# A change to a kernel

A Trainium2 kernel in raw Bass. Each change is traced through the code before it is run; then its result is given, and at the end why.

## The inputs

From the reference program:

~~~python
D_MODEL = 2048
BATCH = 1
SEQ = 256
DEPTH = 1
MIX_WIDTH = D_MODEL
LRU_WIDTH = MIX_WIDTH // 2
GMLP_WIDTH = MIX_WIDTH - LRU_WIDTH
IN_WIDTH = 2 * LRU_WIDTH + 2 * GMLP_WIDTH
LRU_HEADS = 8
LRU_HEAD_DIM = LRU_WIDTH // LRU_HEADS
CONV_WIDTH = 4
CONV_LEFT = 2
LRU_C = 8.0
GMLP_HEADS = 8
GMLP_HEAD_DIM = GMLP_WIDTH // GMLP_HEADS
CHUNK = 128
PEER_HEADS = 8
PEER_KEYS = 128
PEER_EXPERTS = PEER_KEYS * PEER_KEYS
PEER_TOPK = 16
PEER_QDIM = 256
PEER_HALF = PEER_QDIM // 2
PEER_BLOCK = 128
EPS = 1e-6
PLE_DIM = 256
ATT_HEADS = 16
ATT_HD = 64
ATT_W = ATT_HEADS * ATT_HD
ROT_DIM = ATT_HD // 4
ROPE_THETA = 500000.0
DILATION_CFG = ((128, 1), (512, 4), (2048, 16))
HG_HEADS = 8
HG_DK = 128
HG_DV = 128
HG_W = HG_HEADS * HG_DV
HG_F = HG_HEADS * HG_DK
HG_CHUNK = 64
MIX_W = ATT_W + HG_W
SPLITS = (ATT_W, ATT_W, ATT_W, ATT_W,
          HG_F, HG_F, HG_F, HG_W, HG_W)
IN_W = sum(SPLITS)
SPLIT_IDX = [int(i) for i in np.cumsum(SPLITS)[:-1]]
NEG = -1e30
def setup_inputs(seed=0):
    out = dict(first_inputs(seed))
    for name, value in second_inputs(seed + 1).items():
        if name != "x":
            out[name + "_2"] = value
    return out
def setup_inputs(seed=0):
    import zlib
    import numpy as np
    out = dict(_drawn_inputs(seed))
    spreads = {}
    factors = {'lru_b_a': 31.37,
     'lru_b_x': 19.708,
     'gmlp_ln_g': 13.705,
     'gmlp_ln_b': 13.761,
     'lb_fwd_2': 8.0,
     'lb_bwd_2': 8.0,
     'ffn_norm_g': 8.926,
     'gmlp_b_s': 2.744}
    for name, (base, spread) in spreads.items():
        noise = np.random.default_rng([zlib.crc32(name.encode()), seed]).standard_normal(out[name].shape)
        drawn = base * np.exp(spread * noise) if base else spread * noise
        out[name] = __import__('jax').numpy.asarray(drawn.astype(out[name].dtype))
    for name, factor in factors.items():
        out[name] = (out[name] * factor).astype(out[name].dtype)
    return out
~~~

## The kernel

This version passes the check below. Parts that the changes do not touch are left out, as marked.

~~~python
from contextlib import ExitStack
import numpy as np
import concourse.bass as bass
from concourse import mybir
F32 = mybir.dt.float32
F32R = mybir.dt.float32r
I32 = mybir.dt.int32
U32 = mybir.dt.uint32
ALU = mybir.AluOpType
ACT = mybir.ActivationFunctionType
AX_X = mybir.AxisListType.X
P = 128
D = 2048
T = 256
TT = T // P
KC = D // P
NB = 512
KU = KC // 4
EPS = 1e-6
LRU = 1024
# ... lines 21 to 24 left out
CHUNK = 32
NCH = T // CHUNK
# ... lines 27 to 32 left out
C_IDENT = 0
# ... lines 34 to 60 left out
B_LBF, B_LBB, B_PRE, B_HG = 0, 16, 32, 48
B_ROWS = 49
def build(nc, x, mix_norm_g, w_in, conv_w, conv_b, lru_w_a, lru_b_a, lru_w_x, lru_b_x, lru_lambda,
# ... lines 64 to 67 left out
    with ctx:
        def sbuf(name, words, dtype=F32):
            return ctx.enter_context(nc.sbuf_tensor(name, [P, words], dtype))
        sems = {}
        def sem(name):
            if name not in sems:
                sems[name] = ctx.enter_context(nc.semaphore(name))
            return sems[name]
        h_t = sbuf("residual", TT * D)
        h = h_t[:, :].rearrange("p (a d) -> p a d", a=TT)
        act_hi = ctx.enter_context(nc.sbuf_tensor("act_hi", [P, KC, T], F32R))[:, :, :]
        act_lo = ctx.enter_context(nc.sbuf_tensor("act_lo", [P, KC, T], F32R))[:, :, :]
        w_raw = [ctx.enter_context(nc.sbuf_tensor(f"w_raw{s}", [P, KU, NB], F32)) for s in range(4)]
# ... lines 81 to 84 left out
        colsB = sbuf("colsB", B_ROWS)
        stat = sbuf("stat", 64)
        area_t = sbuf("area", 22830)
        vec_t = sbuf("vectors", 2 * P + 128)
        def area(at, *dims, dtype=F32):
            n = int(np.prod(dims))
            v = area_t[:, at:at + n]
            if dtype != F32:
                v = v.bitcast(dtype)
            if len(dims) == 2:
                v = v.rearrange("p (a b) -> p a b", a=dims[0])
            if len(dims) == 3:
                v = v.rearrange("p (a b c) -> p a b c", a=dims[0], b=dims[1])
            if len(dims) == 4:
                v = v.rearrange("p (a b c d) -> p a b c d", a=dims[0], b=dims[1], c=dims[2])
            return v
        bank_t = ctx.enter_context(nc.psum_tensor("banks", [P, 4, 512], F32))
        bank = [bank_t[:, s, :] for s in range(4)]
        pair = [bank_t[:, 2 * j:2 * j + 2, :] for j in range(2)]
        aux_t = ctx.enter_context(nc.psum_tensor("aux", [P, 4, 512], F32))
        aux = [aux_t[:, s, :] for s in range(4)]
        ident = cst[:, C_IDENT:C_IDENT + P]
        chained = {}
        def link(engine, instruction):
            name = f"{engine.engine.name}_own"
            chained[name] = chained.get(name, 0) + 1
            instruction.then_inc(sem(name), 1)
            engine.wait_ge(sem(name), chained[name])
# ... lines 113 to 116 left out
        pair_free = [sem(f"pair_free{j}") for j in range(2)]
        turns = {}
# ... lines 119 to 124 left out
        def load_block(sp, w, turn, j, col, units=range(4)):
# ... lines 126 to 130 left out
        def load_first(sp, w, name, units=range(4)):
            load_block(sp, w, turns[name][0], 0, 0, units)
# ... lines 133 to 209 left out
        def transpose_tokens(pe, src, ready, before, groups=4):
            for a in range(TT):
                pe.wait_ge(sem(ready), a + 1)
                for q in range(groups):
# ... lines 214 to 219 left out
                    last.then_inc(sem("tokens_transposed"), 1)
        def round_transposed(act, before, groups=4):
            for j in range(TT * groups):
                a, q = j // groups, j % groups
                act.wait_ge(sem("tokens_transposed"), before + j + 1)
                nc.scalar.activation(act_hi[:, 4 * q:4 * q + 4, a * P:a * P + P], aux[j % 4].rearrange("p (c t) -> p c t", c=4),
                                     ACT.Copy).then_inc(sem("tokens_rounded"), 1)
        def subtract_transposed(dve, before, groups=4):
            for j in range(TT * groups):
                a, q = j // groups, j % groups
# ... lines 230 to 246 stand in the diff
            link(dve, nc.vector.reciprocal(stat[:, 32 + n:34 + n], stat[:, 16 + n:18 + n]))
        def rms_col(n, a):
            return stat[:, 32 + n + a:33 + n + a]
# ... lines 250 to 253 left out
        gv = area(6144, TT, LRU)
# ... lines 255 to 268 left out
        with nc.Block() as block:
            @block.sync
            def _(sp):
                sp.dma_start(h, x[0].rearrange("(a p) d -> p a d", p=P)).then_inc(sem("x_loaded"), 16)
                sp.dma_start(mix_row, mix_norm_g.broadcast_to([P, D])).then_inc(sem("mix_row_loaded"), 16)
                load_first(sp, w_in, "in")
                load_rest(sp, w_in, "in")
                load_first(sp, w_out, "out")
            @block.gpsimd
            def _(pool):
                nc.gpsimd.memset(xrp[:, :, 0:2], 0.0).then_inc(sem("padded"), 1)
                nc.gpsimd.memset(xrp[:, :, T + 2:T + 3], 0.0).then_inc(sem("padded"), 1)
                subtract_all(pool, "in")
            @block.scalar
            def _(act):
                def load(dst, src, name):
                    act.dma_start(dst, src).then_inc(sem(name), 16)
                load(cst[:, :], constants, "cst_loaded")
                for which, row, src in (
# ... lines 288 to 297 left out
                    (1, B_HG, g_hg_2),
                ):
                    load(vecs[row:row + src.shape[0], which, :], src, "vecs_loaded")
                for g, w in ((0, lru_w_a), (1, lru_w_x)):
# ... lines 302 to 308 stand in the diff
                def read_product(turn, j, dst, func):
                    product_done(act, turn, j)
                    src = pair[j] if dst.shape[1] == TT else pair[j].rearrange("p b (c t) -> p (b c) t", c=2)
                    nc.scalar.activation(dst, src, func).then_inc(pair_free[j], 1)
# ... lines 313 to 323 left out
                def sigmoids(d):
# ... lines 325 to 333 left out
                    for hd in range(8):
                        nc.scalar.activation(rT[:, hd, :], rT[:, hd, :], ACT.Tanh,
                                             scale=lam[:, 7, 8 * d + hd:8 * d + hd + 1]).then_inc(sem("tanh_ready"), 1)
# ... lines 337 to 365 left out
                nc.scalar.activation(act_hi[:, 0:8, :], hsum, ACT.Copy).then_inc(sem("mix_rounded"), 1)
                for j in range(4):
                    act.wait_ge(sem("gmlp_mixed"), j + 1)
                    nc.scalar.activation(act_hi[:, 8 + 2 * j:10 + 2 * j, :], guT[:, 2 * j:2 * j + 2, :], ACT.Copy).then_inc(sem("mix_rounded"), 1)
            @block.vector
            def _(dve):
                def step(instruction):
                    link(dve, instruction)
                dve.wait_ge(sem("vecs_transposed"), 1)
                step(nc.vector.tensor_copy(colsA[:, :], aux[0][:, 0:A_ROWS]))
                step(nc.vector.tensor_copy(colsB[:, :], aux[1][:, 0:B_ROWS]))
                dve.nop().then_inc(sem("cols_ready"), 1)
# ... lines 378 to 384 stand in the diff
                subtract_transposed(dve, 0)
                dve.wait_ge(sem("lam_exp"), 1)
                step(nc.vector.tensor_scalar(lam[:, 3, :], lam[:, 1, :], 2.0, None, ALU.add))
                step(nc.vector.reciprocal(lam[:, 3, :], lam[:, 3, :]))
# ... lines 389 to 398 left out
                for c in range(8):
                    dve.wait_ge(pair_free[c // 4], 1)
# ... lines 401 to 409 left out
                for d in range(2):
# ... lines 411 to 421 left out
                    way = slice(None, None, -1) if d else slice(None)
                    for hd in range(8):
                        step(nc.vector.tensor_tensor_scan(to[:, hd, way], decay[:, hd, way], rT[:, hd, way], 0.0, ALU.mult, ALU.add))
                    if d == 0:
                        dve.nop().then_inc(sem("forward_done"), 1)
                step(nc.vector.tensor_tensor(hsum, hsum, iT, ALU.add))
                for j in range(2):
                    dve.wait_ge(pair_free[j], 2)
                nc.vector.tensor_tensor(hsum, hsum, grT, ALU.mult).then_inc(sem("lru_mixed"), 1)
                for j in range(2):
                    dve.wait_ge(pair_free[j], 4)
                for a in range(TT):
# ... lines 434 to 440 stand in the diff
                    nc.vector.tensor_tensor(gv[:, a, :], gv[:, a, :], ln_b, ALU.add).then_inc(sem("v_ready"), 1)
                dve.wait_ge(sem("mix_rounded"), 1)
                step(nc.vector.tensor_tensor(act_lo[:, 0:8, :], hsum, act_hi[:, 0:8, :], ALU.subtract))
# ... lines 444 to 455 left out
            def _(pe):
                pe.wait_ge(sem("cst_loaded"), 16)
                pe.wait_ge(sem("vecs_loaded"), 16 * 11)
                pe.wait_ge(sem("squares_done"), 1)
# ... lines 460 to 565 left out
        with nc.Block() as block:
            @block.sync
            def _(sp):
                sp.dma_start(ffn_row, ffn_norm_g[0:1, :].broadcast_to([P, D])).then_inc(sem("ffn_row_loaded"), 16)
                sp.dma_start(sk_raw, peer_sub_keys[0].rearrange("h s n k -> n (h s) k")).then_inc(sem("sk_loaded"), 16)
                load_rest(sp, w_out, "out")
                load_first(sp, peer_w_q, "q")
                load_rest(sp, peer_w_q, "q")
                load_first(sp, w_in_2, "in2", (0, 1))
            @block.gpsimd
            def _(pool):
                subtract_all(pool, "out")
                last = sum(turns["q"]) - 1
                subtract_turn(pool, last - 1)
                subtract_block(pool, last, 0)
                pool.wait_ge(sem("routed"), 1)
                for s in range(4):
                    gather_u(pool, 0, 0, s, 0)
                subtract_block(pool, last, 1)
                for s in (2, 3):
                    pool.wait_ge(lo_ready[s % 2], 4 * last + 4)
                    gather_v(s)
            @block.scalar
            def _(act):
# ... lines 590 to 595 left out
                round_block(act, turns["out"][0], 1)
                round_all(act, turns["out"][0] + 1, turns["out"][1] - 1)
# ... lines 598 to 604 stand in the diff
                    turn, j = first + b // 2, b % 2
                    round_block(act, turn, j, (2, 3))
# ... lines 607 to 611 left out
                    nc.scalar.activation(q_block[b % 2], pair[j].rearrange("p b (c t) -> p (b c) t", c=2), ACT.Copy).then_inc(pair_free[j], 1)
# ... lines 613 to 621 left out
            def _(dve):
                def step(instruction):
                    link(dve, instruction)
                first, n = turns["out"]
                for b in range(2 * n):
# ... lines 627 to 633 stand in the diff
                subtract_transposed(dve, 8)
                for b in range(EARLY // 2):
                    dve.wait_ge(sem("scores_moved"), TT * b + 1)
                    for hd in range(2):
                        route(dve, step, 0, 2 * b + hd, scores_0[b % 2][:, 2 * hd:2 * hd + 2, :])
                    dve.nop().then_inc(sem("searched"), 1)
                soften(dve, step, 1, 0, 0, EARLY)
            @block.tensor
            def _(pe):
# ... lines 643 to 648 left out
                pe.wait_ge(sem("squares_done"), 3)
# ... lines 650 to 677 left out
        with nc.Block() as block:
            @block.gpsimd
            def _(pool):
                def gather(a, i, use):
                    for s in range(4):
                        pool.wait_ge(dot_done[s], use)
                        pool.wait_ge(v_used[s], use)
                        gather_u(pool, a, i, s, use)
                        gather_v(s)
                for s in range(2):
                    gather_v(s)
                for a, lo, hi in ((0, 1, ROUNDS // 2), (0, ROUNDS // 2, ROUNDS), (1, 0, ROUNDS)):
                    pool.wait_ge(sem("routed"), HEADS * a + (EARLY if hi < ROUNDS else HEADS))
                    with pool.Fori(lo, hi) as i:
                        gather(a, i, i + a * ROUNDS)
            @block.vector
            def _(dve):
# ... lines 695 to 700 left out
                def round_of(a, i, use):
                    for s in range(4):
# ... lines 703 to 707 left out
                        nc.vector.scalar_tensor_tensor(products, ubuf[s], 1.0, n2[:, a, :], ALU.mult, ALU.mult,
                                                       accum_out=dots[:, s:s + 1]).then_inc(dot_done[s], 1)
# ... lines 710 to 712 left out
                def step(instruction):
                    link(dve, instruction)
# ... lines 715 to 729 left out
            def _(act):
# ... lines 731 to 745 left out
            def _(pe):
# ... lines 747 to 766 left out
        hqT = area(8192, 8, T)
        fT = [area(10240, 8, T), area(12288, 8, T)]
        hv = area(14336, TT, 1024)
        hgT = area(16384, 8, T)
# ... lines 771 to 786 left out
        att_o = aq
        att_bias = cst[:, C_BIAS:C_BIAS + TT * T].rearrange("p (a t) -> p a t", a=TT)
# ... lines 789 to 804 stand in the diff
                sp.dma_start(final_row, final_norm_g.rearrange("(a d) -> a d", a=1).broadcast_to([P, D])).then_inc(sem("final_row_loaded"), 16)
# ... lines 806 to 812 stand in the diff
                    pool.dma_start(pos_i, positions_2[0].rearrange("(a p) -> p a", p=P)).then_inc(sem("positions_loaded"), 16)
# ... lines 814 to 820 stand in the diff
                round_block(act, turns["in2"][0], 0, (0, 1))
                round_transposed(act, 16)
                act.wait_ge(sem("lb_ready"), 1)
                nc.scalar.activation(lb, lb, ACT.Sigmoid).then_inc(sem("lb_done"), 1)
# ... lines 825 to 827 left out
                groups = (
# ... lines 829 to 840 left out
                for unit in range(UNITS):
# ... lines 842 to 846 left out
                    if j is not None:
# ... lines 848 to 850 left out
                        nc.scalar.activation(dst, aux[j % 4].rearrange("p (c t) -> p c t", c=4), ACT.Copy,
                                             scale=ATT_SCALE if j < 4 else 1.0).then_inc(sem("qk_moved"), 1)
                    i = head_step(unit)
                    if i is not None and i < 16:
                        act.wait_ge(sem("att_max"), i + 1)
                        for a in range(TT):
                            nc.scalar.activation(probs[i % 2][:, a, :], probs[i % 2][:, a, :], ACT.Exp, bias=amax[:, i, a:a + 1],
                                                 accum_out=asum[:, i, a:a + 1]).then_inc(sem("probs_ready"), 1)
                    if i is not None and 1 <= i <= 16:
                        hd = i - 1
                        act.wait_ge(sem("probs_transposed"), hd + 1)
# ... lines 862 to 878 stand in the diff
                subtract_transposed(dve, 16)
                step(nc.vector.tensor_tensor(lb[:, 0:8], colsB[:, B_LBF:B_LBF + 8], colsB[:, B_LBF + 8:B_LBF + 16], ALU.subtract))
                nc.vector.tensor_tensor(lb[:, 8:16], colsB[:, B_LBB:B_LBB + 8], colsB[:, B_LBB + 8:B_LBB + 16], ALU.subtract).then_inc(sem("lb_ready"), 1)
# ... lines 882 to 909 left out
                for i in range(18):
                    if i < 16:
# ... lines 912 to 914 left out
                        nc.vector.tensor_tensor(probs[i % 2], aux[i % 2].rearrange("p (a t) -> p a t", a=TT), att_bias,
                                                ALU.add).then_inc(sem("logits_ready"), 1)
                        dve.wait_ge(sem("logits_ready"), i + 1)
                        nc.vector.tensor_reduce(amax[:, i, :], probs[i % 2], AX_X, ALU.max, negate=True).then_inc(sem("att_max"), 1)
                    if i >= 2:
# ... lines 920 to 922 left out
                        nc.vector.tensor_tensor(att_o[:, :, hd, :], aux[3][:, 0:P].rearrange("p (a e) -> p a e", a=TT),
                                                arec[:, hd, :].unsqueeze(2).broadcast_to([P, TT, 64]), ALU.mult).then_inc(sem("att_moved"), 1)
                dve.wait_ge(sem("att_moved"), 16)
# ... lines 926 to 931 stand in the diff
                pe.wait_ge(sem("tokens_moved"), 24)
                first, _ = turns["in2"]
                multiply(pe, first, 3, True)
                for unit in range(8 * 3, UNITS):
                    j = qk_group(unit)
                    if j is not None:
# ... lines 938 to 941 left out
                        src = (aq if j < 4 else ak).rearrange("p a h e -> p a (h e)")
# ... lines 943 to 966 left out
                    if i is not None and i >= 2:
# ... lines 968 to 971 left out
                        for a in range(TT):
                            for k in range(TT):
# ... lines 974 to 980 stand in the diff
                        for c in range(4):
                            last = nc.tensor.transpose(aux[unit - Y_UNIT][:, c * P:c * P + P], src[:, a, (4 * q + c) * P:(4 * q + c) * P + P], ident)
# ... lines 983 to 1039 stand in the diff
                                         ACT.Copy).then_inc(sem("hg_rounded"), 1)
            @block.vector
# ... lines 1042 to 1079 stand in the diff
                        n = d * (NCH - 1) + c
                        new, old = state[c % 2], state[1 - c % 2]
# ... lines 1082 to 1088 stand in the diff
                            to = new[:, 4 * half:4 * half + 4, :]
                            if c:
                                nc.vector.tensor_tensor(to, to, kv, ALU.add).then_inc(sem("state_ready"), 1)
# ... lines 1092 to 1117 stand in the diff
                        for c in range(4):
                            hd, a = 2 * j + c // 2, c % 2
# ... lines 1120 to 1137 stand in the diff
                        nxt = chunk - 1 if d else chunk + 1
                        lo, a = CHUNK * (chunk % 4), chunk // 4
                        if c >= 2:
# ... lines 1141 to 1145 left out
                                last.then_inc(sem("outer_product"), 1)
                        for hd in range(8):
                            if hd % 4 == 0:
# ... lines 1149 to 1155 stand in the diff
                    pe.wait_ge(sem("o_squared"), j + 1)
                    nc.tensor.matmul(bank[j][:, :], ones, osq[:, j, :], start=True, stop=True).then_inc(sem("o_sums"), 1)
        y = area(0, TT, D)
# ... lines 1159 to 1164 left out
        with nc.Block() as block:
            @block.sync
            def _(sp):
                sp.dma_start(p_raw, p_2[0, 0].rearrange("(a p) d -> p a d", p=P)).then_inc(sem("p_loaded"), 16)
                sp.dma_start(w_pp, w_pp_2[0].rearrange("(k p) n -> p k n", p=P)).then_inc(sem("w_pp_loaded"), 16)
                load_rest(sp, w_out_2, "out2")
                sp.dma_start(post_row, g_post_2.broadcast_to([P, D])).then_inc(sem("post_row_loaded"), 16)
                sp.dma_start(ple_row, g_ple_2.broadcast_to([P, D])).then_inc(sem("ple_row_loaded"), 16)
                load_first(sp, w_pg_2, "pg")
                load_rest(sp, w_pg_2, "pg")
                for a in range(TT):
                    sp.wait_ge(sem("out_ready"), a + 1)
                    sp.dma_start(out[0, a * P:a * P + P, :], h[:, a, :]).then_inc(sem("out_stored"), 16)
                sp.wait_ge(sem("out_stored"), 16 * TT)
            @block.gpsimd
            def _(pool):
                subtract_all(pool, "out2")
                subtract_all(pool, "pg")
            @block.scalar
            def _(act):
# ... lines 1185 to 1191 left out
                for j in range(8):
                    act.wait_ge(sem("emb_product"), j + 1)
                    nc.scalar.activation(emb[:, j // 4, (j % 4) * 512:(j % 4) * 512 + 512], aux[j % 4], ACT.Copy).then_inc(sem("emb_moved"), 1)
# ... lines 1195 to 1201 stand in the diff
                squares(act, y, 12, "gated")
                roots(act, 12)
            @block.vector
# ... lines 1205 to 1211 stand in the diff
                    nc.vector.tensor_tensor(h[:, a, :], h[:, a, :], y[:, a, :], ALU.add).then_inc(sem("h4_ready"), 1)
                subtract_transposed(dve, 28)
                for j in range(2):
# ... lines 1215 to 1221 stand in the diff
                    dve.wait_ge(sem("h4_ready"), a + 1)
                    nc.vector.tensor_tensor(h[:, a, :], h[:, a, :], y[:, a, :], ALU.add).then_inc(sem("out_ready"), 1)
            @block.tensor
            def _(pe):
# ... lines 1226 to 1263 left out
~~~

## The check

Each version is built for the chip and then run in the instruction-level simulator with its race detector on. The run must end, and the outputs must be finite and agree with the reference within bounds. A version can fail by a data race, a semaphore race, a deadlock, NaN or inf, wrong values, a read of memory that it has not written, or a refusal by the build. The simulator fills memory that was never written with NaN and refuses most reads of bytes that still belong to an earlier tile.

## Change 1, to the kernel above

~~~diff
--- before.py
+++ after.py
@@ -230,17 +230,19 @@
                 dve.wait_ge(sem("tokens_rounded"), before + j + 1)
                 nc.vector.tensor_tensor(act_lo[:, 4 * q:4 * q + 4, a * P:a * P + P], aux[j % 4].rearrange("p (c t) -> p c t", c=4),
                                         act_hi[:, 4 * q:4 * q + 4, a * P:a * P + P], ALU.subtract).then_inc(sem("tokens_moved"), 1)
-        def squares(act, src, n, ready, step=1):
-            for a in range(TT):
-                if ready:
-                    act.wait_ge(sem(ready), step * (a + 1))
-                link(act, nc.scalar.activation(aux_t[:, 0:src.shape[2] // 512, :].rearrange("p s n -> p (s n)"),
-                                               src[:, a, :], ACT.Square, accum_out=stat[:, n + a:n + a + 1]))
-            act.nop().then_inc(sem("squares_done"), 1)
+        def squares(act, src, n, ready=None):
+            if ready:
+                act.wait_ge(sem(ready), 1)
+            nc.scalar.activation(aux_t[:, 0:src.shape[2] // 512, :].rearrange("p s n -> p (s n)"),
+                                 src[:, 0, :], ACT.Square, accum_out=stat[:, n:n + 1]).then_inc(sem("squares_done"), 1)
         def roots(act, n):
             act.wait_ge(sem("mean_done"), n // 2 + 1)
             nc.scalar.activation(stat[:, 16 + n:18 + n], stat[:, n:n + 2], ACT.Sqrt).then_inc(sem("root_done"), 1)
-        def reciprocal_rms(dve, n, width):
+        def reciprocal_rms(dve, src, n):
+            width = src.shape[2]
+            link(dve, nc.vector.scalar_tensor_tensor(bank_t[:, 0:width // 512, :].rearrange("p s n -> p (s n)"),
+                                                     src[:, 1, :], 1.0, src[:, 1, :], ALU.mult, ALU.mult,
+                                                     accum_out=stat[:, n + 1:n + 2]))
             dve.wait_ge(sem("squares_done"), n // 2 + 1)
             nc.vector.tensor_scalar(stat[:, n:n + 2], stat[:, n:n + 2], 1.0 / width, EPS, ALU.mult, ALU.add).then_inc(sem("mean_done"), 1)
             dve.wait_ge(sem("root_done"), n // 2 + 1)
@@ -302,7 +304,7 @@
                     for d in range(2):
                         load(gates[:, g, d, :, :], w[0, d].rearrange("h c e -> c h e"), "gates_loaded")
                 act.wait_ge(sem("x_loaded"), 16)
-                squares(act, h, 0, None)
+                squares(act, h, 0)
                 roots(act, 0)
                 act.wait_ge(sem("lam_abs"), 1)
                 nc.scalar.activation(lam[:, 1, :], lam[:, 0, :], ACT.Exp).then_inc(sem("lam_exp"), 1)
@@ -378,7 +380,8 @@
                 lam0 = colsA[:, A_LAM:A_LAM + 16]
                 step(nc.vector.tensor_scalar(lam[:, 2, :], lam0, -1.0, None, ALU.mult))
                 nc.vector.tensor_tensor(lam[:, 0, :], lam0, lam[:, 2, :], ALU.min).then_inc(sem("lam_abs"), 1)
-                reciprocal_rms(dve, 0, D)
+                dve.wait_ge(sem("x_loaded"), 16)
+                reciprocal_rms(dve, h, 0)
                 dve.wait_ge(sem("mix_row_loaded"), 16)
                 for a in range(TT):
                     nc.vector.scalar_tensor_tensor(xn[:, a, :], h[:, a, :], rms_col(0, a), mix_row, ALU.mult, ALU.mult).then_inc(sem("n1_ready"), 1)
@@ -434,7 +437,8 @@
                     step(nc.vector.tensor_reduce(stat[:, 60 + a:61 + a], gv[:, a, :], AX_X, ALU.add))
                     step(nc.vector.tensor_scalar(stat[:, 62 + a:63 + a], stat[:, 60 + a:61 + a], -1.0 / LRU, None, ALU.mult))
                     nc.vector.tensor_scalar(gv[:, a, :], gv[:, a, :], stat[:, 62 + a:63 + a], None, ALU.add).then_inc(sem("v_centred"), 1)
-                reciprocal_rms(dve, 2, LRU)
+                dve.wait_ge(sem("v_centred"), 2)
+                reciprocal_rms(dve, gv, 2)
                 dve.wait_ge(sem("ln_loaded"), 48)
                 for a in range(TT):
                     step(nc.vector.scalar_tensor_tensor(gv[:, a, :], gv[:, a, :], rms_col(2, a), ln_g, ALU.mult, ALU.mult))
@@ -598,7 +602,7 @@
                 round_block(act, first, 0, (0, 1))
                 for j in range(2):
                     act.wait_ge(pair_free[j], sum(turns["out"]))
-                squares(act, h, 4, None)
+                squares(act, h, 4)
                 roots(act, 4)
                 round_transposed(act, 8)
                 for b in range(2 * n):
@@ -627,7 +631,9 @@
                     turn, j = first + b // 2, b % 2
                     product_done(dve, turn, j)
                     nc.vector.tensor_tensor(h[:, :, b * NB:b * NB + NB], h[:, :, b * NB:b * NB + NB], pair[j], ALU.add).then_inc(pair_free[j], 1)
-                reciprocal_rms(dve, 4, D)
+                for j in range(2):
+                    dve.wait_ge(pair_free[j], sum(turns["out"]))
+                reciprocal_rms(dve, h, 4)
                 dve.wait_ge(sem("ffn_row_loaded"), 16)
                 for a in range(TT):
                     nc.vector.scalar_tensor_tensor(n2[:, a, :], h[:, a, :], rms_col(4, a), ffn_row, ALU.mult, ALU.mult).then_inc(sem("n2_ready"), 1)
@@ -789,16 +795,66 @@
         ATT_SCALE = 64 ** -0.5
         UNITS = 8 * turns["in2"][1]
         QK_UNIT, HEAD_UNIT = 24, 32
-        Y_UNIT = UNITS - 4
+        Y_UNIT = HEAD_UNIT + 18
+        PREP_UNIT = 8 * 7
         def qk_group(unit):
             return unit - QK_UNIT if QK_UNIT <= unit < HEAD_UNIT else None
         def head_step(unit):
-            i = (unit - HEAD_UNIT) // 2
-            return i if unit >= HEAD_UNIT and unit % 2 == 0 and i < 18 else None
+            return unit - HEAD_UNIT if HEAD_UNIT <= unit < Y_UNIT else None
         def place(unit):
             return turns["in2"][0] + unit // 8, unit // 4 % 2, unit % 4
         lb = vec_t[:, 0:16]
         one_minus_lb = vec_t[:, 16:32]
+        spare = [w_raw[s][:, :, :].rearrange("p k (c t) -> p (k c) t", t=T) for s in range(4)]
+        klast = [area(0, 8, T), spare[1]]
+        bsum = [area(2048, 8, T), spare[2]]
+        qstart = [area(4096, 8, T), spare[3]]
+        qmid = area(6144, 8, T)
+        kmid = area(18432, 8, T)
+        chunk_decay = [vec_t[:, 64 * (d + 1):64 * (d + 2)].rearrange("p (h c) -> p h c", h=8) for d in range(2)]
+        def by_chunk(v):
+            return v.rearrange("p h (c t) -> p (h c) t", t=CHUNK)
+        def of_chunk(v, t):
+            return by_chunk(v)[:, :, t:t + 1].broadcast_to([P, 8 * NCH, CHUNK])
+        def last_of(d):
+            return 0 if d else CHUNK - 1
+        def forget(dve, d):
+            for hd in range(8):
+                col = 8 * d + hd
+                link(dve, nc.vector.tensor_scalar(fT[d][:, hd, :], fT[d][:, hd, :], one_minus_lb[:, col:col + 1], lb[:, col:col + 1],
+                                                  ALU.mult, ALU.add))
+            dve.nop().then_inc(sem("forget_ready"), 1)
+        def complement(dve, d):
+            dve.wait_ge(sem("log_ready"), d + 1)
+            link(dve, nc.vector.tensor_scalar(fT[d], fT[d], -1.0, 1.0, ALU.mult, ALU.add))
+        def sum_logs(dve, d):
+            way = slice(None, None, -1) if d else slice(None)
+            flat = [v.rearrange("p h t -> p (h t)")[:, way] for v in (bsum[d], kmid, klast[d])]
+            nc.vector.tensor_tensor_scan(*flat, 0.0, ALU.mult, ALU.add).then_inc(sem("sum_ready"), 1)
+            dve.wait_ge(sem("sum_ready"), d + 1)
+        def less_mid(d):
+            mid = CHUNK // 2 - (0 if d else 1)
+            nc.vector.tensor_tensor(by_chunk(qmid), by_chunk(bsum[d]), of_chunk(bsum[d], mid), ALU.subtract).then_inc(sem("from_mid"), 1)
+        def to_last(d):
+            nc.vector.tensor_tensor(by_chunk(klast[d]), of_chunk(bsum[d], last_of(d)), by_chunk(bsum[d]), ALU.subtract).then_inc(sem("to_last"), 1)
+        def decays(dve, d):
+            dve.wait_ge(sem("start_exp"), d + 1)
+            link(dve, nc.vector.tensor_copy(chunk_decay[d], qstart[d].rearrange("p h (c t) -> p h c t", t=CHUNK)[:, :, :, last_of(d)]))
+        def take_log(act, d):
+            act.wait_ge(sem("forget_ready"), d + 1)
+            nc.scalar.activation(klast[d], fT[d], ACT.Ln).then_inc(sem("log_ready"), 1)
+        def start_exp(act, d):
+            act.wait_ge(sem("sum_ready"), d + 1)
+            nc.scalar.activation(qstart[d], bsum[d], ACT.Exp).then_inc(sem("start_exp"), 1)
+        def kmid_exp(act, d):
+            act.wait_ge(sem("from_mid"), d + 1)
+            nc.scalar.activation(kmid, qmid, ACT.Exp, scale=-1.0).then_inc(sem("mid_exp"), 1)
+        def qmid_exp(act, d):
+            act.wait_ge(sem("mid_exp"), 2 * d + 1)
+            nc.scalar.activation(qmid, qmid, ACT.Exp).then_inc(sem("mid_exp"), 1)
+        def last_exp(act, d):
+            act.wait_ge(sem("to_last"), d + 1)
+            nc.scalar.activation(klast[d], klast[d], ACT.Exp).then_inc(sem("last_exp"), 1)
         with nc.Block() as block:
             @block.sync
             def _(sp):
@@ -806,7 +862,6 @@
                 sp.dma_start(pre_row, g_pre_2.broadcast_to([P, D])).then_inc(sem("pre_row_loaded"), 16)
                 load_block(sp, w_in_2, turns["in2"][0], 0, 0, (2, 3))
                 load_rest(sp, w_in_2, "in2")
-                load_first(sp, w_out_2, "out2")
             @block.gpsimd
             def _(pool):
                 with nc.allow_non_contiguous_dma(reason="256 positions"):
@@ -814,7 +869,7 @@
                 subtract_all(pool, "in2")
             @block.scalar
             def _(act):
-                squares(act, h, 6, None)
+                squares(act, h, 6)
                 roots(act, 6)
                 squares(act, h, 8, "h3_ready")
                 roots(act, 8)
@@ -862,17 +917,28 @@
                         if hd >= 2:
                             act.wait_ge(sem("att_product"), hd - 1)
                         nc.scalar.activation(probsT[hd % 2], aux[2].rearrange("p (c t) -> p c t", c=2), ACT.Copy).then_inc(sem("probs_moved"), 1)
+                    if unit == PREP_UNIT:
+                        act.wait_ge(sem("tokens_transposed"), 28)
+                        take_log(act, 0)
+                    if unit == PREP_UNIT + 2:
+                        start_exp(act, 0)
+                    if unit == PREP_UNIT + 3:
+                        kmid_exp(act, 0)
+                    if unit == PREP_UNIT + 4:
+                        qmid_exp(act, 0)
+                    if unit == PREP_UNIT + 5:
+                        last_exp(act, 0)
                 read_block(UNITS // 4 - 1)
             @block.vector
             def _(dve):
                 def step(instruction):
                     link(dve, instruction)
-                reciprocal_rms(dve, 6, D)
+                reciprocal_rms(dve, h, 6)
                 dve.wait_ge(sem("final_row_loaded"), 16)
                 for a in range(TT):
                     nc.vector.scalar_tensor_tensor(h[:, a, :], h[:, a, :], rms_col(6, a), final_row, ALU.mult, ALU.mult).then_inc(sem("h3_ready"), 1)
-                reciprocal_rms(dve, 8, D)
                 dve.wait_ge(sem("h3_ready"), 2)
+                reciprocal_rms(dve, h, 8)
                 dve.wait_ge(sem("pre_row_loaded"), 16)
                 for a in range(TT):
                     nc.vector.scalar_tensor_tensor(un[:, a, :], h[:, a, :], rms_col(8, a), pre_row, ALU.mult, ALU.mult).then_inc(sem("un_ready"), 1)
@@ -926,6 +992,24 @@
                 for a in range(TT):
                     o = att_o[:, a].rearrange("p h e -> p (h e)")
                     nc.vector.tensor_tensor(o, o, ag[:, a, :], ALU.mult).then_inc(sem("yatt_ready"), 1)
+                dve.wait_ge(sem("yatt_ready"), 2)
+                for j in range(2):
+                    dve.wait_ge(pair_free[j], turns["in2"][0] + 7)
+                forget(dve, 0)
+                step(nc.vector.memset(kmid, 1.0))
+                step(nc.vector.memset(by_chunk(kmid)[:, :, 0:1], 0.0))
+                complement(dve, 0)
+                sum_logs(dve, 0)
+                less_mid(0)
+                to_last(0)
+                decays(dve, 0)
+                step(nc.vector.tensor_tensor(qstart[0], qstart[0], hqT, ALU.mult))
+                dve.wait_ge(sem("mid_exp"), 2)
+                step(nc.vector.tensor_tensor(qmid, qmid, hqT, ALU.mult))
+                step(nc.vector.tensor_tensor(kmid, kmid, fT[0], ALU.mult))
+                dve.wait_ge(sem("last_exp"), 1)
+                step(nc.vector.tensor_tensor(klast[0], klast[0], fT[0], ALU.mult))
+                forget(dve, 1)
             @block.tensor
             def _(pe):
                 transpose_tokens(pe, un, "un_ready", 16)
@@ -974,7 +1058,7 @@
                                 last = nc.tensor.matmul(aux[3][:, a * 64:a * 64 + 64], probsT[hd % 2][:, k, a * P:a * P + P],
                                                         av[:, k, hd * 64:hd * 64 + 64], start=k == 0, stop=k == TT - 1)
                         last.then_inc(sem("att_product"), 1)
-                    if unit >= Y_UNIT:
+                    if Y_UNIT <= unit < Y_UNIT + 4:
                         a, q = (unit - Y_UNIT) // 2, (unit - Y_UNIT) % 2
                         pe.wait_ge(sem("yatt_ready"), a + 1)
                         src = att_o.rearrange("p a h e -> p a (h e)")
@@ -983,57 +1067,56 @@
                         last.then_inc(sem("tokens_transposed"), 1)
                     turn, j, u = place(unit)
                     multiply_unit(pe, turn, j, u, turn - first in (0, 1, 2, 3, 7))
-        klast = area(0, 8, T)
-        bsum = area(2048, 8, T)
-        qstart = area(4096, 8, T)
-        qmid = area(6144, 8, T)
-        kmid = area(18432, 8, T)
         ktok = area(20480, TT, 8, P)
         inner = bsum
         state = [area(1024 * s, 8, P) for s in range(2)]
-        chunk_decay = vec_t[:, 64:128].rearrange("p (h c) -> p h c", h=8)
         osq = area(0, 4, 512)
         orms = area(2048, 4, 512)
         ones = cst[:, C_ONES:C_ONES + P]
-        def by_chunk(v):
-            return v.rearrange("p h (c t) -> p (h c) t", t=CHUNK)
-        def of_chunk(v, t):
-            return by_chunk(v)[:, :, t:t + 1].broadcast_to([P, 8 * NCH, CHUNK])
         with nc.Block() as block:
+            @block.sync
+            def _(sp):
+                load_first(sp, w_out_2, "out2", (0,))
+                sp.wait_ge(sem("between"), 2 * (NCH - 1))
+                load_first(sp, w_out_2, "out2", (1, 2, 3))
             @block.gpsimd
             def _(pool):
-                for d in range(2):
-                    if d:
-                        pool.wait_ge(sem("inner_product"), 4)
-                    nc.gpsimd.memset(kmid, 1.0).then_inc(sem("scan_mask"), 1)
-                    pool.wait_ge(sem("scan_mask"), 2 * d + 1)
-                    edge = (CHUNK - 1) if d else 0
-                    nc.gpsimd.memset(by_chunk(kmid)[:, :, edge:edge + 1], 0.0).then_inc(sem("scan_mask"), 1)
+                pool.wait_ge(sem("inner_product"), 4)
+                nc.gpsimd.memset(kmid, 1.0).then_inc(sem("scan_mask"), 1)
+                pool.wait_ge(sem("scan_mask"), 1)
+                nc.gpsimd.memset(by_chunk(kmid)[:, :, CHUNK - 1:CHUNK], 0.0).then_inc(sem("scan_mask"), 1)
+                pool.wait_ge(sem("sum_ready"), 2)
+                pool.wait_ge(sem("mid_exp"), 3)
+                nc.gpsimd.tensor_tensor(kmid, kmid, fT[1], ALU.mult).then_inc(sem("kmid_ready"), 1)
+                pool.wait_ge(sem("last_exp"), 2)
+                nc.gpsimd.tensor_tensor(klast[1], klast[1], fT[1], ALU.mult).then_inc(sem("klast_ready"), 1)
+                pool.wait_ge(sem("decays_taken"), 1)
+                nc.gpsimd.tensor_tensor(qstart[1], qstart[1], hqT, ALU.mult).then_inc(sem("qstart_ready"), 1)
+                for j in range(4):
+                    pool.wait_ge(sem("hg_rounded"), j + 1)
+                    nc.gpsimd.tensor_tensor(act_lo[:, 8 + 2 * j:10 + 2 * j, :].rearrange("p h t -> p (h t)"), orms[:, j, :],
+                                            act_hi[:, 8 + 2 * j:10 + 2 * j, :].rearrange("p h t -> p (h t)"), ALU.subtract)
             @block.scalar
             def _(act):
-                round_transposed(act, 24, groups=2)
-                for d in range(2):
-                    act.wait_ge(sem("forget_ready"), d + 1)
-                    if d:
-                        act.wait_ge(sem("between"), NCH - 1)
-                    nc.scalar.activation(klast, fT[d], ACT.Ln).then_inc(sem("log_ready"), 1)
-                    act.wait_ge(sem("sum_ready"), d + 1)
-                    nc.scalar.activation(qstart, bsum, ACT.Exp).then_inc(sem("start_exp"), 1)
-                    act.wait_ge(sem("from_mid"), d + 1)
-                    nc.scalar.activation(kmid, qmid, ACT.Exp, scale=-1.0).then_inc(sem("mid_exp"), 1)
-                    act.wait_ge(sem("mid_exp"), 2 * d + 1)
-                    nc.scalar.activation(qmid, qmid, ACT.Exp).then_inc(sem("mid_exp"), 1)
-                    act.wait_ge(sem("to_last"), d + 1)
-                    nc.scalar.activation(klast, klast, ACT.Exp).then_inc(sem("last_exp"), 1)
+                def move_keys(d):
                     for j in range(4):
                         act.wait_ge(sem("k_transposed"), 4 * d + j + 1)
                         nc.scalar.activation(ktok[:, j // 2, 4 * (j % 2):4 * (j % 2) + 4, :], bank[j][:, :].rearrange("p (c t) -> p c t", c=4),
                                              ACT.Copy).then_inc(sem("k_moved"), 1)
+                round_transposed(act, 24, groups=2)
+                take_log(act, 1)
+                move_keys(0)
+                start_exp(act, 1)
+                kmid_exp(act, 1)
+                qmid_exp(act, 1)
+                last_exp(act, 1)
+                move_keys(1)
                 act.wait_ge(sem("between"), 2 * (NCH - 1))
                 for j in range(4):
                     nc.scalar.activation(osq[:, j, :], aux[j], ACT.Square).then_inc(sem("o_squared"), 1)
-                act.wait_ge(sem("o_mean"), 1)
-                nc.scalar.activation(orms, orms, ACT.Sqrt).then_inc(sem("o_root"), 1)
+                for j in range(4):
+                    act.wait_ge(sem("o_mean"), j + 1)
+                    nc.scalar.activation(orms[:, j, :], orms[:, j, :], ACT.Sqrt).then_inc(sem("o_root"), 1)
                 for j in range(4):
                     act.wait_ge(sem("hg_ready"), j + 1)
                     nc.scalar.activation(act_hi[:, 8 + 2 * j:10 + 2 * j, :].rearrange("p h t -> p (h t)"), orms[:, j, :],
@@ -1042,38 +1125,12 @@
             def _(dve):
                 def step(instruction):
                     link(dve, instruction)
+                subtract_transposed(dve, 24, groups=2)
                 for d in range(2):
-                    way = slice(None, None, -1) if d else slice(None)
-                    last = 0 if d else CHUNK - 1
-                    mid = CHUNK // 2 - (0 if d else 1)
-                    for hd in range(8):
-                        col = 8 * d + hd
-                        f = nc.vector.tensor_scalar(fT[d][:, hd, :], fT[d][:, hd, :], one_minus_lb[:, col:col + 1], lb[:, col:col + 1],
-                                                    ALU.mult, ALU.add)
-                        step(f)
-                    dve.nop().then_inc(sem("forget_ready"), 1)
-                    if d == 0:
-                        subtract_transposed(dve, 24, groups=2)
-                    dve.wait_ge(sem("log_ready"), d + 1)
-                    step(nc.vector.tensor_scalar(fT[d], fT[d], -1.0, 1.0, ALU.mult, ALU.add))
-                    dve.wait_ge(sem("scan_mask"), 2 * d + 2)
-                    flat = [v.rearrange("p h t -> p (h t)")[:, way] for v in (bsum, kmid, klast)]
-                    nc.vector.tensor_tensor_scan(*flat, 0.0, ALU.mult, ALU.add).then_inc(sem("sum_ready"), 1)
-                    dve.wait_ge(sem("sum_ready"), d + 1)
-                    nc.vector.tensor_tensor(by_chunk(qmid), by_chunk(bsum), of_chunk(bsum, mid), ALU.subtract).then_inc(sem("from_mid"), 1)
-                    nc.vector.tensor_tensor(by_chunk(klast), of_chunk(bsum, last), by_chunk(bsum), ALU.subtract).then_inc(sem("to_last"), 1)
-                    dve.wait_ge(sem("start_exp"), d + 1)
-                    step(nc.vector.tensor_copy(chunk_decay, qstart.rearrange("p h (c t) -> p h c t", t=CHUNK)[:, :, :, last]))
-                    step(nc.vector.tensor_tensor(qstart, qstart, hqT, ALU.mult))
-                    dve.wait_ge(sem("mid_exp"), 2 * d + 2)
-                    step(nc.vector.tensor_tensor(qmid, qmid, hqT, ALU.mult))
-                    nc.vector.tensor_tensor(kmid, kmid, fT[d], ALU.mult).then_inc(sem("mid_ready"), 1)
-                    dve.wait_ge(sem("last_exp"), d + 1)
-                    nc.vector.tensor_tensor(klast, klast, fT[d], ALU.mult).then_inc(sem("last_ready"), 1)
                     for j in range(4):
                         dve.wait_ge(sem("inner_product"), 4 * d + j + 1)
                         mask = cst[:, (C_BWD if d else C_FWD):(C_BWD if d else C_FWD) + P].unsqueeze(1).broadcast_to([P, 4, P])
-                        nc.vector.scalar_tensor_tensor(inner[:, 2 * j:2 * j + 2, :].rearrange("p h (a t) -> p (h a) t", a=TT),
+                        nc.vector.scalar_tensor_tensor(inner[d][:, 2 * j:2 * j + 2, :].rearrange("p h (a t) -> p (h a) t", a=TT),
                                                        bank[j][:, :].rearrange("p (c t) -> p c t", c=4), 1e30, mask, ALU.min, ALU.mult).then_inc(sem("inner_ready"), 1)
                     for c in range(NCH - 1):
                         chunk = NCH - 1 - c if d else c
@@ -1082,7 +1139,7 @@
                         if n > 1:
                             dve.wait_ge(sem("between"), max(n - 1, d * (NCH - 1)))
                         if c:
-                            step(nc.vector.tensor_tensor(new, old, chunk_decay[:, :, chunk:chunk + 1].broadcast_to([P, 8, P]), ALU.mult))
+                            step(nc.vector.tensor_tensor(new, old, chunk_decay[d][:, :, chunk:chunk + 1].broadcast_to([P, 8, P]), ALU.mult))
                         for half in range(2):
                             dve.wait_ge(sem("outer_product"), 2 * n + half + 1)
                             kv = bank[2 * (c % 2) + half][:, :].rearrange("p (h v) -> p h v", h=4)
@@ -1092,26 +1149,39 @@
                             else:
                                 nc.vector.tensor_copy(to, kv).then_inc(sem("state_ready"), 1)
                             dve.wait_ge(sem("state_ready"), 2 * n + half + 1)
+                        if d == 0 and c == 0:
+                            complement(dve, 1)
+                        if d == 0 and c == 1:
+                            dve.wait_ge(sem("scan_mask"), 2)
+                            sum_logs(dve, 1)
+                        if d == 0 and c == 2:
+                            less_mid(1)
+                        if d == 0 and c == 3:
+                            to_last(1)
+                        if d == 0 and c == 4:
+                            decays(dve, 1)
+                            dve.nop().then_inc(sem("decays_taken"), 1)
+                        if d == 0 and c == 5:
+                            dve.wait_ge(sem("mid_exp"), 4)
+                            nc.vector.tensor_tensor(qmid, qmid, hqT, ALU.mult).then_inc(sem("qmid_ready"), 1)
+                dve.wait_ge(sem("between"), 2 * (NCH - 1))
+                for j in range(4):
+                    gate = hgT[:, 2 * j:2 * j + 2, :].rearrange("p h t -> p (h t)")
+                    step(nc.vector.scalar_tensor_tensor(gate, aux[j], colsB[:, B_HG:B_HG + 1], gate, ALU.mult, ALU.mult))
                 for j in range(4):
                     dve.wait_ge(sem("o_sums"), j + 1)
-                    mean = nc.vector.tensor_scalar(orms[:, j, :], bank[j][:, :], 1.0 / P, EPS, ALU.mult, ALU.add)
-                    if j < 3:
-                        step(mean)
-                mean.then_inc(sem("o_mean"), 1)
-                dve.wait_ge(sem("o_root"), 1)
-                step(nc.vector.reciprocal(orms, orms))
+                    nc.vector.tensor_scalar(orms[:, j, :], bank[j][:, :], 1.0 / P, EPS, ALU.mult, ALU.add).then_inc(sem("o_mean"), 1)
                 for j in range(4):
-                    step(nc.vector.scalar_tensor_tensor(orms[:, j, :], aux[j], colsB[:, B_HG:B_HG + 1], orms[:, j, :], ALU.mult, ALU.mult))
+                    dve.wait_ge(sem("o_root"), j + 1)
+                    step(nc.vector.reciprocal(orms[:, j, :], orms[:, j, :]))
                     nc.vector.tensor_tensor(orms[:, j, :], orms[:, j, :], hgT[:, 2 * j:2 * j + 2, :].rearrange("p h t -> p (h t)"),
                                             ALU.mult).then_inc(sem("hg_ready"), 1)
-                for j in range(4):
-                    dve.wait_ge(sem("hg_rounded"), j + 1)
-                    nc.vector.tensor_tensor(act_lo[:, 8 + 2 * j:10 + 2 * j, :].rearrange("p h t -> p (h t)"), orms[:, j, :],
-                                            act_hi[:, 8 + 2 * j:10 + 2 * j, :].rearrange("p h t -> p (h t)"), ALU.subtract)
             @block.tensor
             def _(pe):
                 for d in range(2):
-                    pe.wait_ge(sem("mid_ready"), d + 1)
+                    if d:
+                        pe.wait_ge(sem("qmid_ready"), 1)
+                        pe.wait_ge(sem("kmid_ready"), 1)
                     for j in range(4):
                         if d:
                             pe.wait_ge(sem("state_ready"), 2 * (NCH - 1))
@@ -1120,18 +1190,21 @@
                             last = nc.tensor.matmul(bank[j][:, c * P:c * P + P], kmid[:, hd, a * P:a * P + P], qmid[:, hd, a * P:a * P + P],
                                                     start=True, stop=True)
                         last.then_inc(sem("inner_product"), 1)
-                    pe.wait_ge(sem("last_ready"), d + 1)
+                    if d:
+                        pe.wait_ge(sem("klast_ready"), 1)
                     for j in range(4):
                         pe.wait_ge(sem("inner_ready"), 4 * d + j + 1)
                         for c in range(4):
-                            last = nc.tensor.transpose(bank[j][:, c * P:c * P + P], klast[:, 4 * (j % 2) + c, (j // 2) * P:(j // 2) * P + P], ident)
+                            last = nc.tensor.transpose(bank[j][:, c * P:c * P + P], klast[d][:, 4 * (j % 2) + c, (j // 2) * P:(j // 2) * P + P], ident)
                         last.then_inc(sem("k_transposed"), 1)
                     pe.wait_ge(sem("tokens_moved"), 28)
                     for hd in range(8):
                         for a in range(TT):
                             nc.tensor.matmul(aux[hd // 2][:, (hd % 2) * T + a * P:(hd % 2) * T + a * P + P], hv[:, a, hd * P:hd * P + P],
-                                             inner[:, hd, a * P:a * P + P], start=d == 0 and hd % 2 == 0 and a == 0, stop=False, skip_group_check=True)
+                                             inner[d][:, hd, a * P:a * P + P], start=d == 0 and hd % 2 == 0 and a == 0, stop=False, skip_group_check=True)
                     pe.wait_ge(sem("k_moved"), 4 * d + 4)
+                    if d:
+                        pe.wait_ge(sem("qstart_ready"), 1)
                     for c in range(NCH - 1):
                         n = d * (NCH - 1) + c
                         chunk = NCH - 1 - c if d else c
@@ -1149,7 +1222,7 @@
                                 pe.wait_ge(sem("state_ready"), 2 * n + hd // 4 + 1)
                             at = (hd % 2) * T + nxt * CHUNK
                             last = nc.tensor.matmul(aux[hd // 2][:, at:at + CHUNK], state[c % 2][:, hd, :],
-                                                    qstart[:, hd, nxt * CHUNK:nxt * CHUNK + CHUNK], start=False,
+                                                    qstart[d][:, hd, nxt * CHUNK:nxt * CHUNK + CHUNK], start=False,
                                                     stop=d == 1 and c == NCH - 2, skip_group_check=True)
                         last.then_inc(sem("between"), 1)
                 for j in range(4):
@@ -1195,7 +1268,7 @@
                 act.wait_ge(sem("emb_moved"), 8)
                 for j in range(2):
                     act.wait_ge(pair_free[j], sum(turns["out2"]))
-                squares(act, y, 10, None)
+                squares(act, y, 10)
                 roots(act, 10)
                 round_transposed(act, 28)
                 round_and_read(act, "pg", read(ACT.Sigmoid))
@@ -1205,7 +1278,9 @@
             def _(dve):
                 def step(instruction):
                     link(dve, instruction)
-                reciprocal_rms(dve, 10, D)
+                for j in range(2):
+                    dve.wait_ge(pair_free[j], sum(turns["out2"]))
+                reciprocal_rms(dve, y, 10)
                 dve.wait_ge(sem("post_row_loaded"), 16)
                 for a in range(TT):
                     step(nc.vector.scalar_tensor_tensor(y[:, a, :], y[:, a, :], rms_col(10, a), post_row, ALU.mult, ALU.mult))
@@ -1215,7 +1290,8 @@
                     dve.wait_ge(pair_free[j], sum(turns["pg"]))
                 for a in range(TT):
                     nc.vector.tensor_tensor(y[:, a, :], y[:, a, :], emb[:, a, :], ALU.mult).then_inc(sem("gated"), 1)
-                reciprocal_rms(dve, 12, D)
+                dve.wait_ge(sem("gated"), 2)
+                reciprocal_rms(dve, y, 12)
                 dve.wait_ge(sem("ple_row_loaded"), 16)
                 for a in range(TT):
                     step(nc.vector.scalar_tensor_tensor(y[:, a, :], y[:, a, :], rms_col(12, a), ple_row, ALU.mult, ALU.mult))
~~~

### Trace

1. The hunks in order.
- `squares`/`reciprocal_rms`: ACT squares row 0 into `aux_t`. DVE squares row 1 into `bank_t`, with its sum in `stat[:, n+1]`. `squares_done` rises once per call.
- Callers n = 0, 2, 4, 10, 12 gain waits on `x_loaded`, `v_centred`, `pair_free`, `gated`; at n = 8 the wait for `h3_ready` moves ahead of the call.
- Second kernel part: head steps run in units 32..49, `Y_UNIT` = 50, `PREP_UNIT` = 56. `klast`, `bsum`, `qstart` and `chunk_decay` are doubled, with direction 1 in `w_raw[1..3]` and `vec_t[128:192]`.
- The direction 0 preparation moves into the `in2` block, on ACT and DVE.
- The `w_out_2` load moves to the next block, split into (0,) and (1,2,3).
- Pool takes the direction 1 mask, three products and the final `act_lo` subtraction.
- DVE interleaves direction 1 preparation at c = 0..5. The tail gates `hgT` from `aux` before the root.

2. Norm counts. n = 0 needs `squares_done` 1 and n = 12 needs 7; each call now adds one on its activation, so the values match. ACT writes `stat[n]`. DVE writes `stat[n+1]` under `link`, then waits for ACT, so both columns are complete before the mean. `roots` waits for `mean_done`. The root and reciprocal chain is unchanged.

3. Does row 1 exist when DVE reads it? At n = 0, `dve.wait_ge(sem("x_loaded"), 16)` covers it. At n = 2, `v_centred` 2 does. At n = 4 and 10, both `pair_free` waits do. n = 6 starts after a block, n = 8 waits for `h3_ready` 2, n = 12 for `gated` 2. ACT needs only row 0, so a wait of 1 is enough. Row 0 of `h` is overwritten at n = 6 only after `squares_done` 4.

4. Are the `bank_t` banks free? At n = 0 and 8 no product can start, because the tokens come from the result of the norm. At n = 4, 10 and 12 the last `pair_free` value is awaited. At n = 2 width 1024 takes banks 0 and 1, after `pair_free` 4 on both pairs. The PE lines there are left out, but the mixing product needs `v_ready`, which comes later. The new instruction has two SBUF inputs from partition 0 and an fp32 PSUM output, which is legal for VectorE.

5. Unit counts. The widths sum to 9216, giving 18 blocks, 9 turns and `UNITS` = 72. Unit 32 gives i = 0, unit 40 gives i = 8, unit 49 gives i = 17. PE at unit 34 needs probabilities moved by ACT at unit 33; ACT at unit 33 needs transposes from PE at unit 33. PE reaches unit 33 with weights rounded through unit 32. The closer spacing makes no cycle in the visible waits.

6. Y transposes at units 50..53 index `aux[0..3]`. PE waits for `yatt_ready`, which follows `att_moved` 16, so the attention use of `aux` is finished. Nothing printed writes `aux` again in the block. `tokens_transposed` reaches 28.

7. Preparation, direction 0. DVE waits for `pair_free[j]` at first+7, so turns 0..6 are read. ACT must read block 13 before `take_log` at unit 56. The call inside the loop is left out; the trailing `read_block(UNITS // 4 - 1)` shows only block 17 left over, but the exact place is unseen.

8. ACT writes `klast[0]` (words 0..2047) after `tokens_transposed` 28 and `forget_ready` 1, so PE and DVE are done with `att_o`. Then `log_ready` 1, complement, scan, `sum_ready` 1. `start_exp` runs at unit 58, the mid exponentials at 59 and 60, `last_exp` at 61. `kmid` is read by the scan before `from_mid` lets ACT overwrite it. `decays` copies before `qstart` is multiplied. The mask has zeros at position 0 of each 32, the old forward edge. Apart from its own counts, DVE waits only on ACT here, and ACT's waits on DVE point to earlier DVE work.

9. Spare buffers. A `w_raw` tile is 4*512 = 2048 words, equal to 8*256. Units 1..3 of `w_out_2` are loaded after `between` 14, the last PE read of `qstart[1]`. `klast[1]` and `inner[1]` are read earlier by PE. MATMULs complete in program order by the Trainium skill's TensorE page, so that load is ordered. `chunk_decay[1]` ends at word 192 of 384.

10. Direction 1, first trips. ACT performs `take_log(1)` before `move_keys(0)`, so `log_ready` 2 arrives for DVE at c = 0. At c = 1 `scan_mask` 2 needs `inner_product` 4, already reached. `sum_ready` 2 frees `start_exp(1)`. At c = 2 `from_mid` 2 comes, and qmid's PE readers ended with `inner_product` 4. At c = 3 `to_last` 2 comes. At c = 4 DVE waits for `start_exp` 2, then raises `decays_taken`. At c = 5 `mid_exp` is 4 before `qmid_ready`. At c = 6 only the state is updated.

11. Pool's inputs: `kmid` after `mid_exp` 3 and `sum_ready` 2, which follows the complement; `klast[1]` after `last_exp` 2; `qstart[1]` after `decays_taken` 1. Every Pool product has a semaphore awaited by PE. All operands are SBUF, so Pool touches no PSUM. Its elementwise products use the same partitions it wrote, so the skill's cross-core hazard does not arise.

12. State buffers. `state[0]` covers words 0..1023, part of `klast[0]`. DVE writes it after `outer_product` 1, issued by PE after all the transposes. At c = 1 `state[1]` is written after `outer_product` 2. At n = 7 DVE waits for `between` 7. `ktok` is rewritten only after `k_transposed` 5, behind PE's outer products of direction 0.

13. The tail. ACT waits for `between` 14 and reads `aux[j]` for Square; DVE waits for the same value and reads `aux[j]` into `gate`. Is there an order between them? None is printed. Both are reads, so no byte is changed and values cannot differ by memory order. The Trainium skill's PSUM page, however, says two engines reading one bank and quadrant together also collide on the chip. This is a real hardware hazard. Whether the race detector counts a pair of reads cannot be settled from the printed lines.

14. Rest of the tail: `o_mean` and `o_root` go j by j, each with its own count. `hg_ready` j+1 follows the linked reciprocal and gate. ACT rounds and Pool subtracts after `hg_rounded` j+1. `orms` lies over `inner[0]`, finished before `between` 14. The product of output, gain, gate and reciprocal root is the old product reordered.

15. Weighing. No byte race, cycle or changed value is found. The riskiest writes are those into `w_raw[1..3]`, closed by `sp.wait_ge(sem("between"), 2 * (NCH - 1))`. The chief doubt is the unordered pair of reads on `aux[j]`, which would fail as B if the detector checks banks for reads. The unseen place of `read_block` is a smaller doubt. The forecast leans narrowly to a pass.

Verdict before the run: it passes the check (chance of passing: 60 in 100).

### Result

The version failed with a data race.

~~~text
PsumBankConflict: PSUM bank conflict (core 0): Activation READ(aux) and the earlier DVE READ(aux) both use PSUM bank 4, partitions 0-31, and nothing orders them: the earlier instruction is DVE instruction #1322 and engine Activation is only synchronized with DVE instructions through #1321.
Prior Instruction I-9578 : DVE TensorScalarPtr wait:S[between]>=14 out=[dt.float32@area_set+16384:[[22830, 128], [1, 512]]] in=[dt.float32@aux_set:[[2048, 128], [1, 512]], dt.float32@colsB_set+48:[[49, 128], [1, 1]], dt.float32@area_set+16384:[[22830, 128], [1, 512]]] op0=AluOpType.mult reverse0=False op1=AluOpType.mult reverse1=False apply_transpose=False is_tensor_scalar_addr=False is_scalar_tensor_tensor=True is_tensor_tensor_scan=False negate_second_output=False  update:S[DVE_own]++1
Current Instruction I-9397 : ACT Activation wait:S[between]>=14 out=[dt.float32@area_set:[[22830, 128], [1, 512]]] in=[dt.float32@aux_set:[[2048, 128], [1, 512]], 0, 1, 0] func=ActivationFunctionType.Square  update:S[o_squared]++1
~~~

## Trying a fix

Step 13 already found this: ACT's Square on `aux[j]` (I-9397) and DVE's `gate` product (I-9578) both wait only for `between` 14. PSUM bank 4 is `aux[0]`; all four trips share the gap. DVE must wait for `o_squared` j+1, which ACT's read already raises.

~~~diff
--- before.py
+++ after.py
@@ -1167,4 +1167,5 @@
                 dve.wait_ge(sem("between"), 2 * (NCH - 1))
                 for j in range(4):
+                    dve.wait_ge(sem("o_squared"), j + 1)
                     gate = hgT[:, 2 * j:2 * j + 2, :].rearrange("p h t -> p (h t)")
                     step(nc.vector.scalar_tensor_tensor(gate, aux[j], colsB[:, B_HG:B_HG + 1], gate, ALU.mult, ALU.mult))
~~~

Each DVE read of `aux[j]` now follows ACT's Square on that bank, while ACT may go on only to later banks. ACT's squares need only `between` 14, so no cycle arises, and no count changes because the wait adds no increment. The remaining risk is a fault in the rest of the tail or the last block, which the stop hid. The printed orders there look complete, so a pass is likely. Chance of passing: 87 in 100.

The patched version passed the check.

The run confirms that the edge from each Square to DVE's `gate` read cures the conflict; the patched version was not run on a chip. "DVE must wait for `o_squared` j+1" is too strong: ACT could instead wait for DVE's read. The patch gives up the overlap of the two reads of one `aux[j]`. DVE's kept wait for `between` 14 is now implied, so it adds no order.

## Why change 1 failed

Two engines that read one PSUM bank and quadrant need an order between them, as two writers do. By the Trainium skill's PSUM page, ScalarE-read with VectorE-read on one bank and quadrant raises `PSUM_COLLISION`, and colliding readers mostly get wrong data. Before the change, DVE's read of `aux[j]` followed its wait for `o_root` 1, which ACT raised after all four squares.

On a chip the run could report that error and read wrong data wherever the two reads overlap in time (this kernel: not run on a chip).

The trace in hindsight. Step 13 wrote of the order between the two reads "None is printed". It then said that "values cannot differ by memory order", and left open whether the detector counts a pair of reads. "None is printed" holds. The remark on values misleads, because such a pair can return wrong data on a chip if the reads overlap. The run settles what was left open: the check counts an unordered pair in one bank and quadrant as a data race.

Step 15 called this the chief doubt and still leaned to a pass. The removed lines gave a further clue, because the old read stood behind `dve.wait_ge(sem("o_root"), 1)` and the change moved it ahead of that wait. Each engine's own wait for `between` 14 orders its reads behind PE, but the two waits put neither reader behind the other. The patched version passed, so its run showed no second fault behind this one.

To carry over. When a PSUM read is moved earlier onto a semaphore that another engine's reader of the same bank also waits for, look for an edge between the two readers.
